# A change to a kernel

A Trainium2 kernel in raw Bass. Each change is traced through the code before it is run; then its result is given, and at the end why.

## The inputs

From the reference program:

~~~python
D_MODEL = 1024
BATCH = 1
SEQ = 512
DEPTH = 2
EPS_RMS = 1e-6
EPS_LN = 1e-5
W_CONV = D_MODEL
CONV_K = 31
W_POOL = D_MODEL
POOL_WINDOWS = (2, 4, 8, 16)
POOL_GROUPS = len(POOL_WINDOWS)
POOL_GW = W_POOL // POOL_GROUPS
W_EVEN_IN = 3 * W_CONV + 2 * W_POOL
W_EVEN_MIX = W_CONV + W_POOL
LRU_HEADS = 12
LRU_HD = 128
W_LRU = LRU_HEADS * LRU_HD
LRU_CONV_K = 4
LRU_C = 8.0
N_EVEN = (DEPTH + 1) // 2
N_ODD = DEPTH // 2
N_A_LAYERS = DEPTH // 2
N_B_LAYERS = DEPTH - N_A_LAYERS
SSM_GROUP = 16
SSM_GROUPS = D_MODEL // SSM_GROUP
SSM_STATE = 64
SSM_CHUNK = 128
DT_MIN = 1e-3
DT_MAX = 1e-1
HEAD_DIM = 64
N_HEADS = D_MODEL // HEAD_DIM
N_KV_HEADS = N_HEADS // 4
GQA_GROUP = N_HEADS // N_KV_HEADS
WINDOW = 128
ATTN_BLOCK = 128
ROPE_THETA = 500000.0
ROT_DIM = HEAD_DIM // 4
D_FF = 4 * D_MODEL
PLE_DIM = 256
RMS_EPS = 1e-6
NEG_INF = -1e30
_drawn_inputs = setup_inputs
def setup_inputs(seed=0):
    out = dict(first_inputs(seed))
    for name, value in second_inputs(seed + 1).items():
        if name != "x":
            out[name + "_2"] = value
    return out
def setup_inputs(seed=0):
    import zlib
    import numpy as np
    out = dict(_drawn_inputs(seed))
    spreads = {}
    factors = {'norm_even': 4.147,
     'conv_a_b': 8.0,
     'ln_a_g': 8.0,
     'ln_a_b': 8.0,
     'pool_b': 8.0,
     'norm_odd': 6.184,
     'b_rg': 8.0,
     'b_ig': 8.0,
     'norm_mix_2': 6.611,
     'ssm_lambda_re_2': 64.0,
     'ssm_log_dt_2': 2.714,
     'ssm_b_re_2': 3.684,
     'ssm_b_im_2': 3.704,
     'ssm_c_re_2': 3.753,
     'ssm_c_im_2': 3.718,
     'kv_norm_2': 8.0,
     'attn_sinks_2': 24.665,
     'norm_ple_2': 8.0,
     'norm_final_2': 7.99}
    for name, (base, spread) in spreads.items():
        noise = np.random.default_rng([zlib.crc32(name.encode()), seed]).standard_normal(out[name].shape)
        drawn = base * np.exp(spread * noise) if base else spread * noise
        out[name] = __import__('jax').numpy.asarray(drawn.astype(out[name].dtype))
    for name, factor in factors.items():
        out[name] = (out[name] * factor).astype(out[name].dtype)
    return out
~~~

## The kernel

This version passes the check below. Parts that the changes do not touch are left out, as marked.

~~~python
import itertools
import math
from collections import deque
from contextlib import ExitStack
import numpy as np
import concourse.bass as bass
from concourse import mybir
F32 = mybir.dt.float32
F32R = mybir.dt.float32r
ALU = mybir.AluOpType
ACT = mybir.ActivationFunctionType
AX = mybir.AxisListType
T = 512
# ... lines 14 to 48 left out
ODD_UNIT = {
    "X": lambda h: ("in_odd", 0, h), "R": lambda g: ("rgig", 0, g), "G": lambda h: ("in_odd", 0, 12 + h),
    "O": lambda n: ("out_odd", 0, n), "Q": lambda n: ("out_odd4", 0, n),
# ... lines 52 to 67 left out
ORDER = ([EVEN_UNIT[k](c) for k, c in EVEN] + [ODD_UNIT[k](c) for k, c in ODD]
         + [("glu", 0, n + 8 * (1 - g)) for n in range(8) for g in range(2)]
         + [("proj0", 0, h) for h in range(2)] + mlp_units(0) + [("gate0", 0, n) for n in range(8)]
         + att_units() + mlp_units(1) + [("gate1", 0, n) for n in range(8)])
IDX = {what: i for i, what in enumerate(ORDER)}
# ... lines 73 to 84 left out
    def inc(self, name, key, by=1):
        s = self.sem(name)
        self.count[name] += by
        assert (name, key) not in self.value, (name, key)
        self.value[name, key] = self.count[name]
        return s, by
    def at(self, name, key):
        s = self.sem(name)
        assert self.known is None or (name, key) in self.known, (name, key)
        return s, self.known[name, key] if self.known else 1
class Banks:
    def __init__(self, aps):
        self.queue, self.bank = deque((ap, None) for ap in aps), {}
    def take(self, key, freed_by):
        ap, before = self.queue.popleft()
        self.queue.append((ap, freed_by if isinstance(freed_by, tuple) else (freed_by, key)))
        self.bank[key] = ap
        return ap, before
    def add(self, ap, before):
        self.queue.append((ap, before))
def program(nc, ctx, known, D):
    m = Signals(nc, ctx, known)
    inc, at = m.inc, m.at
# ... lines 108 to 120 left out
    SM = sb("SM", [128, 16])
# ... lines 122 to 130 left out
    ACC = sb("ACC", [128, T])
# ... lines 132 to 136 left out
    banks = Banks(psum[:6])
# ... lines 138 to 193 left out
    Q = sb("Q", [128, 8, T], F32, sub)
# ... lines 195 to 207 left out
    def tmp(i):
        return TMP[:, i, 0:T]
# ... lines 210 to 224 left out
    def lo_of(i):
        return "w_lo0" if i == 0 else "w_lo"
# ... lines 227 to 235 left out
    def weights(i):
        return WH[:, i % NS, :], WL[:, i % NS, :]
    def mm3(pe, out, wh, wl, xh, xl, start, stop):
        pe.matmul(out, wh, xh, start=start, stop=False)
        pe.matmul(out, wl, xh, start=False, stop=False)
        return pe.matmul(out, wh, xl, start=False, stop=stop)
    def linear(pe, what, xh, xl, chunks, freed_by, ready=None, between={}):
        i = IDX[what]
        wh, wl = weights(i)
        b, before = banks.take(what, freed_by)
        if before:
            pe.wait_ge(*at(*before))
        pe.wait_ge(*at("w_lo" if ready else "w_hi", i))
        chunks = list(chunks)
        ws = {c: slice(n * 128, n * 128 + 128) for n, c in enumerate(chunks)}
        def product(w, x, c, start=False, stop=False):
            return pe.matmul(b[:, :], w[:, ws[c]], x[:, c, :], start=start, stop=stop)
        for n, c in enumerate(chunks):
            if ready:
                pe.wait_ge(*at("x_hi", (ready, c)))
            product(wh, xh, c, start=n == 0)
            if ready:
                product(wl, xh, c)
            else:
                product(wh, xl, c)
            if n in between:
                between[n]()
        if not ready:
            pe.wait_ge(*at("w_lo", i))
        for c in chunks:
            if ready:
                pe.wait_ge(*at("x_lo", (ready, c)))
                last = product(wh, xl, c, stop=c == chunks[-1])
            else:
                last = product(wl, xh, c, stop=c == chunks[-1])
        last.then_inc(*inc("unit", what))
    FIRST = ("hh0 hh1 hl0 hh2 hh3 lh0 lh1 hh4 lh2 hl1 hh5 lh3 hl2 hh6 lh4 hl3 hh7 lh5 hl4 lh6 lh7 hl5 hl6 hl7").split()
    def first_unit(pe, what):
        wh, wl = weights(0)
        b, _ = banks.take(what, "evac_d")
        pe.wait_ge(*at("w_hi", 0))
        for n, p in enumerate(FIRST):
            c = int(p[2])
            ws = slice(128 * c, 128 * c + 128)
# ... lines 280 to 285 left out
            last = pe.matmul(b[:, :], wl[:, ws] if p[0] == "l" else wh[:, ws], (P0l if p[1] == "l" else P0h)[:, c, :],
# ... lines 287 to 291 left out
    def acc2(k):
        return tmp(ACC2.get(k, 8))
    def square(act, k, c, src, fast=False):
        step = 2 if fast else 1
        dst = ACC[:, :] if c == 0 else acc2(k) if fast and c == 1 else tmp(c % 2)
# ... lines 297 to 300 left out
        act.activation(dst, src, ACT.Square).then_inc(*inc("sq", (k, c)))
    def add_square(pool, k, c, fast=False):
# ... lines 303 to 305 left out
        pool.wait_ge(*at("sq", (k, c)))
        if c > step:
            pool.wait_ge(*at("acc", (k, c - step)))
        pool.tensor_tensor(ACC[:, :], ACC[:, :], tmp(c % 2), ALU.add).then_inc(*inc("acc", (k, c)))
    def add_square2(dve, k, c):
        dve.wait_ge(*at("sq", (k, c)))
        if c > 3:
            dve.wait_ge(*at("acc2", (k, c - 2)))
        dve.tensor_tensor(acc2(k), acc2(k), tmp(1), ALU.add).then_inc(*inc("acc2", (k, c)))
    def stat_sums(pe, k, fast=False, pool=banks):
        b, before = pool.take(("sums", k), "stat_ms")
# ... lines 317 to 321 left out
        sums = [ACC[:, :], acc2(k)] if fast else [ACC[:, :]]
        for j in range(4):
            for i, x in enumerate(sums):
                last = pe.matmul(b[:, j:j + 1], x[:, j * 128:j * 128 + 128], MEAN[:, 0:1],
                                 start=i == 0, stop=i == len(sums) - 1)
        last.then_inc(*inc("stat_sums", k))
    def stat_mean(dve, k, eps=1e-6):
        dve.wait_ge(*at("stat_sums", k))
        dve.tensor_scalar(SM[:, 4:8], banks.bank["sums", k][:, 0:4], eps, None, ALU.add).then_inc(
            *inc("stat_ms", ("sums", k)))
    def stat_root(pool, k):
        pool.wait_ge(*at("stat_ms", ("sums", k)))
        pool.tensor_tensor(SM[:, 8:12], SM[:, 4:8], SM[:, 0:4], ALU.pow).then_inc(*inc("stat_root", k))
    def stat_spread(pe, k, pool=banks):
        b, before = pool.take(("spread", k), "ln_n" if k == "ln" else "rs")
        if before:
            pe.wait_ge(*at(*before))
        pe.wait_ge(*at("stat_root", k))
        for j in range(4):
            last = pe.transpose(b[:, j * 128:j * 128 + 128], SM[:, 8 + j:9 + j].to_broadcast([128, 128]), ident)
        last.then_inc(*inc("stat_spread", k))
    NORMS = ["even", "ln", "odd", "final", "mix", "mlp0", "ple0", "att", "mlp1", "ple1", "out"]
    def rs(k):
        return RS[:, NORMS.index(k) % 2, :]
    def stat_copy(act, k):
        act.wait_ge(*at("stat_spread", k))
        act.activation(rs(k), banks.bank["spread", k][:, :], ACT.Copy).then_inc(*inc("rs", ("spread", k)))
    def scaled(dve, out, what, k):
        dve.wait_ge(*at("unit", what))
        dve.wait_ge(*at("rs", ("spread", k)))
        return dve.tensor_tensor(out, banks.bank[what][:, :], rs(k), ALU.mult)
# ... lines 353 to 360 left out
    def add_to_h(dve, what, n, key, before=None):
# ... lines 362 to 380 left out
    def pe_even(pe):
# ... lines 382 to 384 left out
        for n, (kind, c) in enumerate(EVEN):
# ... lines 386 to 388 left out
            elif kind in "GABFS":
                linear(pe, what, P0h, P0l, range(8), "evac_d", None,
                       {0: lambda: stat_sums(pe, "even"), 6: lambda: spread_even(pe)} if n == 3 else {})
            elif kind == "P":
                i = IDX[what]
                wh, wl = weights(i)
                pe.wait_ge(*at("w_lo", i))
                for g in range(2):
                    for j in range(2):
                        o = 4 * c + 2 * g + j
                        b, before = banks.take(("yb", o), "evac_d")
                        pe.wait_ge(*at(*before))
                        for kc in range(2):
                            ws = slice(((g * 2 + kc) * 2 + j) * 128, ((g * 2 + kc) * 2 + j) * 128 + 128)
                            x = 4 * c + 2 * g + kc
                            pe.wait_ge(*at("d_lo", x))
                            last = mm3(pe, b[:, :], wh[:, ws], wl[:, ws], E2h[:, x, :], E2l[:, x, :], kc == 0, kc == 1)
# ... lines 406 to 409 left out
            elif kind == "K":
                linear(pe, what, E1h, E1l, range(8), "h", "yb" if c == 0 else None,
                       {2: {4: lambda: ln_mean(pe)},
                        4: {1: lambda: stat_sums(pe, "ln", True), 7: lambda: stat_spread(pe, "ln")}}.get(c, {}))
            else:
                linear(pe, what, E2h, E2l, range(8), "h", "ya" if c == 0 else None)
    def ln_mean(pe):
        b, before = banks.take("mean", "ln_sub")
# ... lines 418 to 423 left out
    def act_even(act):
        act.wait_ge(*at("const_d", 0))
        act.activation(SM[:, 12:13], SM2[:, 0:1], ACT.Exp)
# ... lines 427 to 443 left out
        act.activation(SM[:, 13:14], SM2[:, 0:1], ACT.Tanh, scale=0.5)
# ... lines 445 to 458 left out
    def conv_first(act, p):
        for c in (2 * p, 2 * p + 1):
            act.wait_ge(*at("evac_d", ("in_even", 0, c)))
# ... lines 462 to 466 left out
    def act_even_follow(act, n, s):
        kind, c = EVEN[n]
        what = even_what(n)
        if kind == "G" and s == 0:
            act.wait_ge(*at("evac_d", what))
            act.activation(tmp(2 + c % 2), tmp(2 + c % 2), ACT.Tanh, scale=0.5).then_inc(*inc("glu_tanh", c))
# ... lines 473 to 475 left out
        elif kind == "S" and s == 0:
            act.wait_ge(*at("evac_d", what))
            act.activation(E1hf[:, c, :], E1hf[:, c, :], ACT.Silu).then_inc(*inc("b_silu", c))
        elif kind == "P" and s == 1:
            for o in range(4 * c, 4 * c + 4):
                act.wait_ge(*at("evac_d", ("yb", o)))
                split_hi(act, "yb", o, E1h[:, o, :], E1lf[:, o, :], vec("pool_scale", o))
        elif kind == "F" and s == 0:
            act.wait_ge(*at("evac_d", what))
# ... lines 485 to 521 left out
    def dve_even(dve):
# ... lines 523 to 526 left out
        dve.memset(SM[:, 0:4], -0.5).then_inc(*inc("const_d", 0))
# ... lines 528 to 554 left out
    def dve_even_follow(dve, n, s, parameters):
        kind, c = EVEN[n]
        what = even_what(n)
        if kind == "G" and s == 0:
            if c > 1:
                dve.wait_ge(*at("evac_d", ("in_even", 0, c - 2)))
            scaled(dve, tmp(2 + c % 2), what, "even").then_inc(*inc("evac_d", what))
        elif kind == "A" and s == 0:
            dve.wait_ge(*at("unit", what))
            dve.wait_ge(*at("glu_sig", c))
            dve.tensor_tensor(chunk(c), banks.bank[what][:, :], tmp(2 + c % 2), ALU.mult).then_inc(*inc("evac_d", what))
        elif kind == "B" and s == 0:
# ... lines 567 to 570 left out
            scaled(dve, TMP[:, 4 + c % 2, 16:16 + T], what, "even").then_inc(*inc("evac_d", what))
# ... lines 572 to 576 left out
        elif kind == "S" and s == 0:
            scaled(dve, E1hf[:, c, :], what, "even").then_inc(*inc("evac_d", what))
        elif kind == "P" and s == 0:
            for o in range(4 * c, 4 * c + 4):
                dve.wait_ge(*at("unit", what if o % 4 == 3 else ("yb", o)))
                dve.wait_ge(*at("b_silu", o))
                dve.scalar_tensor_tensor(E1lf[:, o, :], banks.bank["yb", o][:, :], vec("pool_b", o), E1hf[:, o, :],
                                         ALU.add, ALU.mult).then_inc(*inc("evac_d", ("yb", o)))
# ... lines 585 to 587 left out
        elif kind == "F" and s == 0:
            scaled(dve, AG[:, c, :], what, "even").then_inc(*inc("evac_d", what))
# ... lines 590 to 629 left out
    def pool_even(pool):
# ... lines 631 to 639 left out
        stat_root(pool, "even")
        lows(pool, 5)
        pool.memset(TMP[:, 4:8, 0:16], 0.0).then_inc(*inc("win_zero", 0))
        for n in range(len(EVEN) + 3):
            for s in (3, 2, 1, 0):
                if s == 0 and n < len(EVEN):
                    if EVEN[n] == ("K", 1):
                        conv_sums(pool, 3)
                    elif EVEN[n] == ("K", 2):
                        for i in range(8):
                            add_square(pool, "ln", i, True)
                        stat_root(pool, "ln")
# ... lines 652 to 663 left out
    def pool_even_follow(pool, n, s):
        kind, c = EVEN[n]
        what = even_what(n)
        if kind == "G" and s == 0:
            pool.wait_ge(*at("glu_tanh", c))
            t = tmp(2 + c % 2)
            pool.tensor_scalar(t, t, 0.5, 0.5, ALU.mult, ALU.add).then_inc(*inc("glu_half", c))
            pool.wait_ge(*at("glu_half", c))
            pool.wait_ge(*at("rs", ("spread", "even")))
            pool.tensor_tensor(t, t, rs("even"), ALU.mult).then_inc(*inc("glu_sig", c))
        elif kind == "B" and s == 0:
            g = c // 2
            src = 4 + c % 2
            pool.wait_ge(*at("evac_d", what))
# ... lines 678 to 701 left out
    rbanks.bank = banks.bank
    def pe_odd(pe):
        for _ in range(2):
            rbanks.queue.append(banks.queue.popleft())
        for n, (kind, c) in enumerate(ODD):
            what = odd_what(n)
            i = IDX[what]
            wh, wl = weights(i)
# ... lines 710 to 715 left out
            elif kind == "R":
                pe.wait_ge(*at("w_lo", i))
                for h in range(4 * c, 4 * c + 4):
                    pe.wait_ge(*at("x_lo", ("xc", h)))
                    for j, r in enumerate("ri"):
                        b, before = rbanks.take((r, h), "evac_a")
                        pe.wait_ge(*at(*before))
                        ws = slice((h % 4) * 256 + 128 * j, (h % 4) * 256 + 128 * j + 128)
                        last = mm3(pe, b[:, :], wh[:, ws], wl[:, ws], Yh[:, h, :], Yl[:, h, :], True, True)
                        last.then_inc(*inc("unit", what if (h % 4, j) == (3, 1) else (r, h)))
            else:
# ... lines 727 to 731 left out
                pe.wait_ge(*at("w_lo", i))
                for j in range(2):
                    b, before = banks.take(("q4", 2 * c + j), "h")
                    pe.wait_ge(*at(*before))
                    for kc in range(4):
                        if n == len(ODD) - 4 and j == 0:
                            pe.wait_ge(*at("x_lo", ("y", 8 + kc)))
                        ws = slice((4 * j + kc) * 128, (4 * j + kc) * 128 + 128)
                        last = mm3(pe, b[:, :], wh[:, ws], wl[:, ws], Yh[:, 8 + kc, :], Yl[:, 8 + kc, :], kc == 0, kc == 3)
# ... lines 741 to 743 left out
            if (kind, c) == ("X", 0):
                stat_sums(pe, "odd", pool=rbanks)
# ... lines 746 to 749 left out
    def lru_t(h):
        return tmp(2 + h % 4)
    def lru_s(h):
        return tmp((0, 1, 6, 7)[h % 4])
# ... lines 754 to 764 left out
    def xc(h):
        return XC[0][:, h % 8, :] if h % 8 < 7 else tmp(8)
# ... lines 767 to 772 left out
    def act_odd(act):
        for n in range(len(ODD) + 3):
            for s, i in late(n):
                act_last(act, i, s)
            if n >= len(ODD):
                continue
# ... lines 779 to 814 left out
            elif (kind, c) in (("X", 2), ("X", 9), ("G", 5)):
                act.activation(SM[:, 12 + c % 2:13 + c % 2], SM2[:, 0:1], ACT.Sigmoid)
# ... lines 817 to 845 left out
    def act_last(act, n, s):
# ... lines 847 to 854 left out
        elif kind == "Q" and s == 0:
            for i in (2 * c, 2 * c + 1):
# ... lines 857 to 859 left out
                act.activation(sq_buf(i), H[:, i, :], ACT.Square).then_inc(*inc("sq", ("final", i)))
# ... lines 861 to 921 left out
    def dve_last(dve, n, s):
        kind, c = ODD[n]
        what = odd_what(n)
# ... lines 925 to 932 left out
        elif kind == "Q" and s == 0:
# ... lines 934 to 954 left out
    def pool_odd(pool):
        pool.wait_ge(*at("unit", ("out_even", 0, 7)))
        pool.memset(XP[:, :, 0:3], 0.0).then_inc(*inc("xp_zero", 0))
        for n in range(len(ODD)):
# ... lines 959 to 965 left out
            if n == 0:
                stat_root(pool, "odd")
# ... lines 968 to 981 left out
            if ODD[n] in (("Q", 1), ("Q", 2)):
# ... lines 983 to 1096 left out
        tt(sw(4), sw(4), sw(0), ALU.mult, name="coef")
        yield
    def dve_b(dve, r):
        br, bi = v3(SPT[:, SC["br"]:SC["br"] + 512]), v3(SPT[:, SC["bi"]:SC["bi"] + 512])
        x, y, op = ((br, bi, ALU.subtract), (bi, br, ALU.add))[r]
        u0, u1 = v3(tmp(8)), v3(ACC[:, :])
# ... lines 1103 to 1156 left out
    def act_b(act):
        act.wait_ge(*at("bx_zero", 0))
        act.wait_ge(*at("bb", 1))
        for r in range(2):
            for par in range(2):
                ps = slice(64 * par, 64 * par + 64)
# ... lines 1163 to 1212 left out
    def act_pad(act, kind, q):
# ... lines 1214 to 1219 left out
        for r in range(2):
            act.wait_ge(*at(f"{kind}_sum", (q, r)))
            for par in range(2):
                ps = slice(64 * par, 64 * par + 64)
# ... lines 1224 to 1229 left out
    def sq_buf(i):
        return (tmp(0), tmp(1), tmp(8), ACC[:, :])[i % 4]
    def pe_square_sums(pe, chunks):
        for c in chunks:
            if c == 0:
                _, before = banks.take(("sums", "final"), "stat_ms")
                pe.wait_ge(*at(*before))
            b = banks.bank["sums", "final"]
            pe.wait_ge(*at("sq", ("final", c)))
# ... lines 1239 to 1241 left out
            last.then_inc(*(inc("stat_sums", "final") if c == 7 else inc("sq_mm", c)))
    def pe_norms(pe):
        b, before = banks.take(("spread", "mix"), "rs")
        pe.wait_ge(*at(*before))
        pe.wait_ge(*at("stat_root", "mix"))
# ... lines 1247 to 1249 left out
        b, before = banks.take(("spread", "final"), "rs")
        pe.wait_ge(*at(*before))
        pe.wait_ge(*at("stat_root", "final"))
# ... lines 1253 to 1255 left out
    def dve_norms(dve):
        b = banks.bank["sums", "final"]
        dve.wait_ge(*at("stat_sums", "final"))
        dve.tensor_scalar(SM2[:, 8:12], b[:, 0:8:2], 1e-6, None, ALU.add).then_inc(*inc("first_ms", 0))
        dve.wait_ge(*at("first_ms", 0))
        dve.scalar_tensor_tensor(SM2[:, 12:16], SM2[:, 8:12], 1e-6, b[:, 1:8:2], ALU.mult, ALU.add).then_inc(
            *inc("stat_ms", ("sums", "final")))
    def pool_norms(pool):
        pool.wait_ge(*at("stat_ms", ("sums", "final")))
        pool.tensor_tensor(SM2[:, 20:24], SM2[:, 12:16], SM2[:, 4:8], ALU.pow).then_inc(*inc("stat_root", "mix"))
        pool.tensor_tensor(SM2[:, 16:20], SM2[:, 8:12], SM2[:, 0:4], ALU.pow).then_inc(*inc("stat_root", "final"))
    def u_buf(q):
        return tmp(q % 2).rearrange("p (j c) -> p j c", j=4)
    def steps(ap):
        return ap.rearrange("p (c j) -> p c j", j=4)
    def u_part(q):
        return tmp(8) if q % 2 else ACC[:, :]
    def pool_u(pool, q):
        pool.wait_ge(*at("rs", ("spread", "mix")))
        if q > 3:
            pool.wait_ge(*at("u_made", q - 2))
        pool.tensor_tensor(u_part(q), H[:, q, :], rs("mix"), ALU.mult).then_inc(*inc("u_part", q))
# ... lines 1278 to 1288 left out
    def dve_root_steps(dve):
        dve.wait_ge(*at("stat_root", "mix"))
# ... lines 1291 to 1294 left out
    def pe_steps_root(pe):
        b, before = banks.take("rs4", ("u4_d", 1))
# ... lines 1297 to 1346 left out
    def pe_transposes(pe, q):
        pe.wait_ge(*at("px", q))
        for r in range(2):
            b, before = banks.take(("mt", q, r), "mt")
# ... lines 1351 to 1361 left out
    def pe_toeplitz(pe, q):
        z = q % 3
        b, before = banks.take(("tt", q), "tt_copy")
# ... lines 1365 to 1389 left out
    def pe_v(pe, q):
        for r in range(2):
            b, before = vbanks.take(("v", q, r), "state")
# ... lines 1393 to 1413 left out
    def dve_turn_in(dve, q):
        c, s = (t[:, q, :, :].rearrange("p g c -> p (g c)") for t in (COS, SIN))
        vr, vi = (banks.bank["v", q, r][:, :] for r in range(2))
        t0, t1 = tmp(2), tmp(3)
# ... lines 1418 to 1457 left out
    def pe_y(pe, q):
        z = q % 3
        b, before = ybanks.take(("y", q), "gelu")
# ... lines 1461 to 1483 left out
    vbanks.bank = ybanks.bank = banks.bank
# ... lines 1485 to 1572 left out
    def pe_glu_start(pe, chunks):
        for what in GLU[:3]:
            i = IDX[what]
            wh, wl = weights(i)
            if chunks[0] == 0:
                _, before = banks.take(what, "evac_a" if what[2] > 7 else "evac_d")
                pe.wait_ge(*at(*before))
                pe.wait_ge(*at("w_lo", i))
            b = banks.bank[what]
            for c in chunks:
                pe.wait_ge(*at("g_lo7" if c == 7 else "g_lo", ("g", c)))
                ws = slice(128 * c, 128 * c + 128)
                last = mm3(pe, b[:, :], wh[:, ws], wl[:, ws], P0h[:, c, :], P0l[:, c, :], c == 0, c == 7)
            if chunks[-1] == 7:
                last.then_inc(*inc("unit", what))
    def pe_glu(pe):
        pe_glu_start(pe, range(7, 8))
        for what in GLU[3:]:
            linear(pe, what, P0h, P0l, range(8), "evac_a" if what[2] > 7 else "evac_d")
    def act_glu(act):
        for n in range(9):
            if n < 8:
# ... lines 1595 to 1599 left out
                act.activation(tmp(2 + n % 2), banks.bank[gate][:, :], ACT.Sigmoid).then_inc(*inc("evac_a", gate))
# ... lines 1601 to 1603 left out
    def dve_glu(dve):
        for n in range(9):
            if n < 8:
                value = ("glu", 0, n)
                s = tmp(2 + n % 2)
                if n == 0:
                    dve.wait_ge(*at("rs", ("spread", "final")))
                    dve.wait_ge(*at("u_part", 7))
                dve.scalar_tensor_tensor(H[:, n, :], H[:, n, :], vec("final_norm", n), rs("final"), ALU.mult,
# ... lines 1613 to 1615 left out
                dve.tensor_tensor(s, s, banks.bank[value][:, :], ALU.mult).then_inc(*inc("evac_d", value))
                dve.wait_ge(*at("evac_d", value))
# ... lines 1618 to 1630 left out
    def p_buf(l, kc):
        return PB[:, kc, :] if l else tmp(4 + kc)
# ... lines 1633 to 1641 left out
    def pe_proj(pe, l, h, pool=banks):
        what = (f"proj{l}", 0, h)
        wh, wl = weights(IDX[what])
        xh, xl = p_split(l, 0)
        pe.wait_ge(*at("w_lo", IDX[what]))
        for n in range(4):
            c = 4 * h + n
            b, before = pool.take(("pj", l, c), "evac_a")
            pe.wait_ge(*at(*before))
            for kc in range(2):
                if h == 0 and n == 0:
                    pe.wait_ge(*at("x_lo", (("p", l), kc)))
                ws = slice((n * 2 + kc) * 128, (n * 2 + kc) * 128 + 128)
                pe.matmul(b[:, :], wh[:, ws], xh[:, kc, :], start=kc == 0, stop=False)
                yield
                pe.matmul(b[:, :], wl[:, ws], xh[:, kc, :], start=False, stop=False)
                yield
                last = pe.matmul(b[:, :], wh[:, ws], xl[:, kc, :], start=False, stop=kc == 1)
# ... lines 1660 to 1670 left out
        return (R2h, R2l) if q % 2 else (P1h, P1l)
    def mlp_norm(l):
        return (P0h, P0l) if l else (P1h, P1l)
    def mlp_tmp(q, c):
        return tmp(2 + c % 4)
    def pe_mlp(pe, l):
        k = f"mlp{l}"
        for part, q in MLP:
            for c in range(8):
                what = (f"{part}{l}", 0, 8 * q + c) if part == "up" else (f"down{l}", q, c)
                if part == "up":
                    linear(pe, what, *mlp_norm(l), range(8), "evac_d", k if (q, c) == (0, 0) else None)
                else:
                    linear(pe, what, *mlp_split(l, q), range(8), "h", (f"hidden{l}", q) if c == 0 else None)
                if (part, q, c) == ("up", 0, 0):
                    stat_sums(pe, k)
                elif (part, q, c) == ("up", 0, 1):
                    stat_spread(pe, k)
    def act_mlp(act, l):
        k = f"mlp{l}"
        for part, q in MLP:
            for c in range(8):
                what = (f"{part}{l}", 0, 8 * q + c) if part == "up" else (f"down{l}", q, c)
                highs(act, IDX[what] + 4)
                if part == "up":
                    if (q, c) == (0, 0):
                        continue
                    if (q, c) == (0, 1):
                        stat_copy(act, k)
                        act_hidden(act, l, q, 0)
                    act_hidden(act, l, q, c)
                elif q == 3:
                    norm_in_act(act, f"ple{l}", c, [(f"ple{l}", mlp_norm(l)[0], vec("norm_ple", 8 * l + c))], what)
    def act_hidden(act, l, q, c):
        s = mlp_tmp(q, c)
        act.wait_ge(*at("evac_d", (f"up{l}", 0, 8 * q + c)))
        act.activation(mlp_split(l, q)[0][:, c, :], s, ACT.Square)
        act.activation(s, s, ACT.Square).then_inc(*inc("x_hi", ((f"hidden{l}", q), c)))
    def dve_hidden(dve, l, q, c):
        what = (f"up{l}", 0, 8 * q + c)
        dve.wait_ge(*at("unit", what))
        dve.wait_ge(*at("rs", ("spread", f"mlp{l}")))
        dve.scalar_tensor_tensor(mlp_tmp(q, c), banks.bank[what][:, :], 0.0, rs(f"mlp{l}"), ALU.max,
                                 ALU.mult).then_inc(*inc("evac_d", what))
    def dve_hidden_lo(dve, l, q, c):
        xh, xl = mlp_split(l, q)
        split_lo(dve, (f"hidden{l}", q), c, xl[:, c, :], mlp_tmp(q, c), xh[:, c, :])
    def dve_mlp(dve, l):
        for part, q in MLP:
            for c in range(9):
                if part == "up":
                    if (q, c) == (0, 0):
                        stat_mean(dve, f"mlp{l}")
                        continue
                    if (q, c) == (0, 1):
                        dve_hidden(dve, l, q, 0)
                    if c < 8:
                        dve_hidden(dve, l, q, c)
                    if c > 0:
                        dve_hidden_lo(dve, l, q, c - 1)
                else:
                    if c < 8:
                        n = (f"down{l}", q - 1, c) if q else (("wo", 0, c) if l else ("glu", c))
                        add_to_h(dve, (f"down{l}", q, c), c, (f"down{l}", q, c), n)
                    if q == 3 and c > 0:
                        xh, xl = mlp_norm(l)
                        split_lo_scaled(dve, f"ple{l}", c - 1, xl[:, c - 1, :], H[:, c - 1, :],
                                        vec("norm_ple", 8 * l + c - 1), xh[:, c - 1, :])
    def pool_mlp(pool, l):
        for part, q in MLP:
            for c in range(8):
                what = (f"{part}{l}", 0, 8 * q + c) if part == "up" else (f"down{l}", q, c)
                lows(pool, IDX[what] + 4)
                if (part, q, c) == ("up", 0, 0):
                    stat_root(pool, f"mlp{l}")
                elif part == "down" and q == 3:
# ... lines 1747 to 1757 stand in the diff
        return banks.bank[f"gate{l}", 0, c][:, :]
    def act_ple(act):
        for n in range(8):
            if n == 0:
                highs(act, IDX[("gate0", 0, n)] + 4)
                continue
            if n == 1:
                stat_copy(act, "ple0")
                act_ple_gate(act, 0, 0)
            act_ple_gate(act, 0, n)
            highs(act, IDX[("gate0", 0, n)] + 4)
            for c in [0, 1] if n == 1 else [n]:
                norm_in_act(act, "att", c, ple_outs(c), ("ple", 0, c))
    def act_last_ple(act):
        for n in range(8):
            if n == 0:
                highs(act, IDX[("gate1", 0, n)] + 4)
                continue
            if n == 1:
                stat_copy(act, "ple1")
                act_ple_gate(act, 1, 0)
            if n == 7:
                act_last_halves(act)
                continue
            act_ple_gate(act, 1, n)
            highs(act, IDX[("gate1", 0, n)] + 4)
            for c in [0, 1] if n == 1 else [n]:
                act_last_chunk(act, c)
    def act_last_chunk(act, c):
        act.wait_ge(*at("h", ("ple", 1, c)))
        square(act, "out", c, H[:, c, :])
        act.activation(PJ[:, c, :], H[:, c, :], ACT.Copy, scale=vec("norm_final", c)).then_inc(*inc("weighted", c))
    def half(t):
        return slice(256 * t, 256 * t + 256)
    def act_last_halves(act):
        b = tmp(2)
# ... lines 1794 to 1800 stand in the diff
                act.wait_ge(*at("h", ("last", 0)))
                act.wait_ge(*at("acc", ("out", 5)))
            act.activation(tmp(1)[:, half(t)], H[:, 7, half(t)], ACT.Square).then_inc(*inc("sq", ("last", t)))
            act.activation(PJ[:, 7, half(t)], H[:, 7, half(t)], ACT.Copy, scale=vec("norm_final", 7)).then_inc(
# ... lines 1805 to 1817 stand in the diff
            dve.tensor_tensor(H[:, 7, half(t)], H[:, 7, half(t)], b[:, half(t)], ALU.add).then_inc(
                *(inc("h", ("ple", 1, 7)) if t else inc("h", ("last", 0))))
    def act_ple_gate(act, l, n):
        act.wait_ge(*at("evac_d", (f"gate{l}", 0, n)))
        act.activation(ple_bank(l, n), ple_bank(l, n), ACT.Sigmoid).then_inc(*inc("ple_sig", (l, n)))
    def dve_ple_sum(dve, l, c):
        s = ple_bank(l, c)
        dve.wait_ge(*at("ple_sig", (l, c)))
        dve.wait_ge(*at("evac_a", ("pj", l, c)))
        dve.tensor_tensor(s, s, PJ[:, c, :], ALU.mult).then_inc(*inc("ple_y", (l, c)))
        dve.wait_ge(*at("ple_y", (l, c)))
        dve.wait_ge(*at("h", (f"down{l}", 3, c)))
        dve.tensor_tensor(H[:, c, :], H[:, c, :], s, ALU.add).then_inc(*inc("h", ("ple", l, c)))
    def dve_kv(dve, c):
        split_lo_scaled(dve, "kv", c, P2l[:, c, :], H[:, c, :], vec("kv_norm", c), P2h[:, c, :])
    def dve_q_in(dve, chunks):
        for c in chunks:
            split_lo_scaled(dve, "att", c, P0l[:, c, :], H[:, c, :], vec("norm_mix", 8 + c), P0h[:, c, :])
    def dve_ple(dve):
        stat_mean(dve, "ple0")
        for c in range(8):
            if c != 1:
                scaled(dve, ple_bank(0, c), ("gate0", 0, c), "ple0").then_inc(*inc("evac_d", ("gate0", 0, c)))
            if c == 0:
                scaled(dve, ple_bank(0, 1), ("gate0", 0, 1), "ple0").then_inc(*inc("evac_d", ("gate0", 0, 1)))
            if c > 1:
                dve_kv(dve, c - 1)
            dve_ple_sum(dve, 0, c)
            if c == 1:
                dve_kv(dve, 0)
            if c in (2, 3, 4):
                dve_q_in(dve, [c - 2])
        dve_kv(dve, 7)
    def dve_last_ple(dve):
        stat_mean(dve, "ple1")
        for c in range(8):
            if c == 7:
                dve_last_halves(dve)
                continue
            if c != 1:
                scaled(dve, ple_bank(1, c), ("gate1", 0, c), "ple1").then_inc(*inc("evac_d", ("gate1", 0, c)))
            if c == 0:
                scaled(dve, ple_bank(1, 1), ("gate1", 0, 1), "ple1").then_inc(*inc("evac_d", ("gate1", 0, 1)))
            dve_ple_sum(dve, 1, c)
    def pool_ple(pool, l):
        for n in range(9):
            if n < 8:
                lows(pool, IDX[(f"gate{l}", 0, n)] + 4)
                if n == 0:
                    stat_root(pool, f"ple{l}")
            if l == 0 and n < 8:
                add_square(pool, "att", n)
            elif l and n < 7:
                add_square(pool, "out", n)
    ROPE_SWAP = [8, 9, 10, 11, 12, 13, 14, 15, 0, 1, 2, 3, 4, 5, 6, 7] + list(range(16, 32))
    def rope_buf(key):
        return tmp(2 * key[1]) if key[0] == "k" else RP[:, key[1] % 2, :]
    def rope_what(key):
        return ("wk" if key[0] == "k" else "wq", 0, key[1])
    def rope_out(key):
        return KT[:, key[1], :] if key[0] == "k" else Q[:, key[1], :]
    def dve_rope_tables(dve):
        dve.wait_ge(*at("ld_rope", 0))
        dve.wait_ge(*at("rs", ("spread", "att")))
        for j in range(2):
            dve.tensor_tensor(RO[:, j, :], RO[:, j, :], rs("att"), ALU.mult).then_inc(*inc("rope_rs", j))
    def dve_rope(dve, key):
        what = rope_what(key)
        b = banks.bank[what][:, :]
        dve.wait_ge(*at("unit", what))
        if key == ("k", 0):
            dve.wait_ge(*at("rope_rs", 1))
        if key[0] == "q" and key[1] < 2:
            dve.wait_ge(*at("unit", ("wv", 0, 1)))
        dve.tensor_tensor(rope_buf(key), b, RO[:, 0, :], ALU.mult).then_inc(*inc("rope_m", ("cos", key)))
        dve.wait_ge(*at("rope_m", ("cos", key)))
# ... lines 1894 to 1897 left out
        dve.tensor_tensor(rope_out(key), rope_buf(key), b, ALU.add).then_inc(*inc("evac_d", what))
    def pe_values(pe, hf):
        what = ("wv", 0, hf)
        wh, wl = weights(IDX[what])
        pe.wait_ge(*at("w_lo", IDX[what]))
        for tb in range(4):
            if hf == 0:
                _, before = banks.take(("v", tb), "evac_a")
                pe.wait_ge(*at(*before))
            o = banks.bank["v", tb][:, 0:256]
            for kc in range(4):
                c = 4 * hf + kc
                ts, ws = slice(128 * tb, 128 * tb + 128), slice(256 * kc, 256 * kc + 256)
                pe.matmul(o, P2h[:, c, ts], wh[:, ws], start=c == 0, stop=False)
                pe.matmul(o, P2h[:, c, ts], wl[:, ws], start=False, stop=False)
                last = pe.matmul(o, P2l[:, c, ts], wh[:, ws], start=False, stop=c == 7)
# ... lines 1914 to 1926 left out
    HALF = [slice(0, 64), slice(64, 128)]
    def pe_scores(pe, n):
        a, c0, blk, k0, nk = place(n)
        ks = slice(128 * blk - 128 + k0, 128 * blk + 128)
        bs = []
        for hf in range(2):
            b, before = banks.take(("s", n, hf), "att_s")
            pe.wait_ge(*at(*before))
            bs.append(b)
        pe.wait_ge(*at("evac_d", ("wq", 0, c0 + 1)))
        for j in range(2):
            for hf, p_ in enumerate(HALF):
                last = pe.matmul(bs[hf][:, 256 * j:256 * j + nk], Q[p_, c0 + j, 128 * blk:128 * blk + 128],
# ... lines 1940 to 1992 left out
    def wt_buf(n, hf):
        return tmp(6 + hf)
    def pe_weights(pe, n):
        for hf in halves(n):
            b, before = banks.take(("wt", n, hf), "evac_a")
# ... lines 1998 to 2009 left out
    def pe_out(pe, n):
        a, c0, blk, k0, nk = place(n)
        b, before = banks.take(("o", n), "x_lo")
# ... lines 2013 to 2022 left out
    def out_parts(n):
        a, c0, blk, k0, nk = place(n)
        cs, ts = slice(c0, c0 + 2), slice(128 * blk, 128 * blk + 128)
# ... lines 2026 to 2033 left out
    def pe_att(pe):
        linear(pe, ("wk", 0, 0), P2h, P2l, range(8), "evac_d", "kv")
        stat_sums(pe, "att")
        linear(pe, ("wk", 0, 1), P2h, P2l, range(8), "evac_d")
# ... lines 2038 to 2040 left out
        for n in range(4):
            linear(pe, ("wq", 0, n), P0h, P0l, range(8), "evac_d")
# ... lines 2043 to 2063 left out
    fbanks.bank = banks.bank
# ... lines 2065 to 2071 left out
    def pe_queries(pe, n):
        what = ("wq", 0, n)
        wh, wl = weights(IDX[what])
        b, before = fbanks.take(what, "evac_d")
        pe.wait_ge(*at(*before))
        pe.wait_ge(*at("w_hi", IDX[what]))
        for c in range(8):
            ws = slice(128 * c, 128 * c + 128)
            pe.matmul(b[:, :], wh[:, ws], P0h[:, c, :], start=c == 0, stop=False)
            yield
            pe.matmul(b[:, :], wh[:, ws], P0l[:, c, :], start=False, stop=False)
            yield
        pe.wait_ge(*at("w_lo", IDX[what]))
        for c in range(8):
            last = pe.matmul(b[:, :], wl[:, 128 * c:128 * c + 128], P0h[:, c, :], start=False, stop=c == 7)
# ... lines 2087 to 2089 left out
    def wo_unit(part, n):
        return (part, 0, n // 2) if n % 2 else (part, "half", n // 2)
    def wo_sum(part, n):
        return ("wo", 0, n) if part == "wob" else (part, n)
    def pe_wo(pe, part, j, pool):
        what = (part, 0, j)
        wh, wl = weights(IDX[what])
        first = 4 if part == "wob" else 0
        pe.wait_ge(*at("w_lo", IDX[what]))
        if j == 0:
            pe.wait_ge(*at("x_lo", ("o", 15 if first else 7)))
        for m in range(2):
            n = 2 * j + m
            b, before = pool.take((part, n), ("h", wo_sum(part, n)))
            pe.wait_ge(*at(*before))
            for kc in range(4):
                ws = slice((4 * m + kc) * 128, (4 * m + kc) * 128 + 128)
                pe.matmul(b[:, :], wh[:, ws], P1h[:, first + kc, :], start=kc == 0, stop=False)
                yield
                pe.matmul(b[:, :], wl[:, ws], P1h[:, first + kc, :], start=False, stop=False)
                yield
                last = pe.matmul(b[:, :], wh[:, ws], P1l[:, first + kc, :], start=False, stop=kc == 3)
# ... lines 2112 to 2114 left out
    def dve_wo(dve, part, n):
        dve.wait_ge(*at("unit", wo_unit(part, n)))
        dve.wait_ge(*at("h", wo_sum("woa", n) if part == "wob" else ("ple", 0, n)))
        dve.tensor_tensor(H[:, n, :], H[:, n, :], banks.bank[part, n][:, :], ALU.add).then_inc(
            *inc("h", wo_sum(part, n)))
    def act_att(act):
# ... lines 2121 to 2125 left out
        act.wait_ge(*at("evac_d", ("wk", 0, 1)))
# ... lines 2127 to 2150 left out
    def dve_att(dve):
        dve_q_in(dve, (3, 4))
        stat_mean(dve, "att")
        dve_q_in(dve, (5, 6))
        dve.wait_ge(*at("stat_root", "att"))
        dve.tensor_copy(RK[:, :], SM[:, 8:12]).then_inc(*inc("v_root", 0))
        dve_q_in(dve, [7])
        dve_rope_tables(dve)
        for n in range(2):
            dve_rope(dve, ("k", n))
        for n in range(3):
            dve_rope(dve, ("q", n))
        for n in range(18):
            if n < 16:
                dve_scores(dve, n, 0)
                dve_scores(dve, n, 1)
            if n > 2:
                dve_out(dve, n - 3)
            if n > 11:
                dve_wo(dve, "woa", n - 12)
            if n == 7:
                dve_rope(dve, ("q", ROT_AT[7]))
            if 0 < n < 17:
                dve_sum(dve, n - 1)
            if n < 16:
                dve_maxima(dve, n)
            if n in ROT_AT and n < 7:
                dve_rope(dve, ("q", ROT_AT[n]))
            if n == 4:
                dve_p(dve, 1)
        dve_out(dve, 15)
        dve_wo(dve, "woa", 6)
        dve_wo(dve, "woa", 7)
        for n in range(9):
            if n < 8:
                dve_wo(dve, "wob", n)
            if n > 0:
                split_lo_scaled(dve, "mlp1", n - 1, P0l[:, n - 1, :], H[:, n - 1, :], vec("norm_mlp", 7 + n),
                                P0h[:, n - 1, :])
    def pool_att(pool):
        lows(pool, IDX[("wk", 0, 0)] + 4)
        stat_root(pool, "att")
        lows(pool, IDX[("wv", 0, 0)] + 4)
        for n in range(4):
            lows(pool, IDX[("wq", 0, n)] + 4)
        for n in range(18):
            if 0 < n < 17:
                pool_weights(pool, n - 1)
            if n - 1 in FILLED:
                lows(pool, IDX[FILLED[n - 1]] + 4)
        lows(pool, IDX[("woa", 0, 3)] + 4)
        for n in range(8):
            add_square(pool, "mlp1", n)
            if n in (0, 2, 4, 7):
                lows(pool, IDX[("wob", 0, n // 2)] + 4)
    OUT = {}
    def out_bank(j, half):
        return OUT["out", j, half]
    def pe_turn(pe, c, j):
        pe.wait_ge(*(at("weighted", (7, j // 2)) if c == 7 else at("weighted", c)))
        if ("out", j, c // 4) not in OUT:
            OUT["out", j, c // 4], before = banks.take(("out", j, c // 4), "out")
            pe.wait_ge(*at(*before))
        x = 128 * (c % 4)
        last = pe.transpose(out_bank(j, c // 4)[:, x:x + 128], PJ[:, c, 128 * j:128 * j + 128], ident)
        if c % 4 == 3:
            last.then_inc(*inc("turned", (j, c // 4)))
    def pe_end(pe):
        assert len(banks.queue) == 8
        for t in range(2):
            _, before = banks.take(("sums", ("out", t)), "stat_ms")
            pe.wait_ge(*at(*before))
        def sums(x, t, last=False):
            b = banks.bank["sums", ("out", t)]
            for j in range(2):
                p = pe.matmul(b[:, j:j + 1], x[:, 256 * t + j * 128:256 * t + j * 128 + 128], MEAN[:, 0:1],
                              start=not last and j == 0, stop=last and j == 1)
            return p
# ... lines 2229 to 2247 stand in the diff
            act.wait_ge(*at("turned", (j, 0)))
            act.activation(Q[:, 2 * j, :], out_bank(j, 0)[:, :], ACT.Copy, scale=SM[:, 8 + j:9 + j]).then_inc(*inc("out_a", j))
    def dve_end(dve):
        for t in range(2):
            b = banks.bank["sums", ("out", t)]
# ... lines 2253 to 2262 stand in the diff
            pool.tensor_tensor(SM[:, 8 + 2 * t:10 + 2 * t], SM[:, 4 + 2 * t:6 + 2 * t], SM[:, 0:2], ALU.pow).then_inc(
                *inc("stat_root", ("last", t)))
    def tensor(pe):
        pe.wait_ge(*at("const_d", 0))
        pe_even(pe)
        pe_odd(pe)
        pe_ssm(pe)
        pe_glu(pe)
        for h in range(2):
            for _ in pe_proj(pe, 0, h):
                pass
        pe_mlp(pe, 0)
        pe_ple(pe, 0)
        pe_att(pe)
        pe_mlp(pe, 1)
        pe_ple(pe, 1)
        pe_end(pe)
    def scalar(act):
        act_even(act)
        act_odd(act)
        act_ssm(act)
        act_p(act, 0)
        act_glu(act)
        for h in range(2):
            highs(act, IDX[("proj0", 0, h)] + 4)
            act_proj(act, 0, range(4 * h, 4 * h + 4))
        act_mlp(act, 0)
        act_ple(act)
        act_att(act)
        act_mlp(act, 1)
        act_last_ple(act)
        act_end(act)
    def vector(dve):
        dve_even(dve)
        dve_odd(dve)
        dve_ssm(dve)
        dve_p(dve, 0)
        dve_glu(dve)
        dve_mlp(dve, 0)
        dve_ple(dve)
        dve_att(dve)
        dve_mlp(dve, 1)
        dve_last_ple(dve)
        dve_end(dve)
    def gpsimd(pool):
        pool_even(pool)
        pool_odd(pool)
        pool_ssm(pool)
        pool_glu(pool)
        lows(pool, IDX[("proj0", 0, 1)] + 4)
        pool_mlp(pool, 0)
        pool_ple(pool, 0)
        pool_att(pool)
        pool_mlp(pool, 1)
        pool_ple(pool, 1)
        pool_end(pool)
    def sync(sp):
        sp_start(sp)
        for i in range(NR, len(ORDER)):
            if i not in range(GLU0 + 3, GLU0 + 6):
                fetch(sp, i)
            if i == IDX[("out_even", 1, 7)] + 6:
                sp.wait_ge(*at("unit", ("out_even", 1, 7)))
                sp.dma_start(SPT[:, :], D["ssm"]).then_inc(*inc("ld_ssm", 0, 16))
            elif i in (IDX[("out_odd", 0, 0)] + 5, IDX[("out_odd", 0, 0)] + 6):
                for d in range(2):
                    sp_px_zero(sp, 2 * (i - IDX[("out_odd", 0, 0)] - 5) + d)
            elif i == GLU0 + 1:
                sp_zeros(sp)
            elif i == GLU0 + 2:
                sp_ssm(sp)
            elif i == GLU0 + 5:
                sp.wait_ge(*at("ca", 7))
                for kc in range(2):
                    sp.dma_start(p_buf(0, kc), D["pT"][0][:, kc, :]).then_inc(*inc(f"ld_p{kc}", 0, 16))
# ... lines 2338 to 2343 left out
        for j in range(4):
            sp.wait_ge(*at("out_a", j))
            sp.wait_ge(*at("out_d", j))
            sp.dma_start(D["out"][j], Q[:, 2 * j:2 * j + 2, :]).then_inc(*inc("st_out", j, 16))
# ... lines 2348 to 2355 left out
def matrices(x):
# ... lines 2357 to 2359 left out
    return {
# ... lines 2361 to 2364 left out
        "gate1": x["w_ple_gate_2"][1], "proj0": x["w_ple_proj_2"][0], "proj1": x["w_ple_proj_2"][1],
# ... lines 2366 to 2384 left out
    for i, what in enumerate(order):
# ... lines 2386 to 2488 left out
~~~

## The check

Each version is built for the chip and then run in the instruction-level simulator with its race detector on. The run must end, and the outputs must be finite and agree with the reference within bounds. A version can fail by a data race, a semaphore race, a deadlock, NaN or inf, wrong values, a read of memory that it has not written, or a refusal by the build. The simulator fills memory that was never written with NaN and refuses most reads of bytes that still belong to an earlier tile.

## Change 1, to the kernel above

~~~diff
--- before.py
+++ after.py
@@ -1747,11 +1747,27 @@
                     add_square(pool, f"ple{l}", c)
     def pe_ple(pe, l):
         for n in range(8):
+            if (l, n) == (1, 7):
+                pe_last_unit(pe)
+                continue
             linear(pe, (f"gate{l}", 0, n), *mlp_norm(l), range(8), ("h", ("ple", l, n)), f"ple{l}" if n == 0 else None)
             if n == 0:
                 stat_sums(pe, f"ple{l}")
             elif n == 1:
                 stat_spread(pe, f"ple{l}")
+    def pe_last_unit(pe):
+        what = ("gate1", 0, 7)
+        i = IDX[what]
+        wh, wl = weights(i)
+        xh, xl = mlp_norm(1)
+        b, before = banks.take(what, ("h", ("ple", 1, 7)))
+        pe.wait_ge(*at(*before))
+        pe.wait_ge(*at("w_lo", i))
+        for t in range(2):
+            for c in range(8):
+                ws = slice(128 * c, 128 * c + 128)
+                last = mm3(pe, b[:, half(t)], wh[:, ws], wl[:, ws], xh[:, c, half(t)], xl[:, c, half(t)], c == 0, c == 7)
+            last.then_inc(*inc("unit", what if t else ("gate1", "half", 7)))
     def ple_outs(n):
         return [("kv", P2h, vec("kv_norm", n)), ("att", P0h, vec("norm_mix", 8 + n))]
     def ple_bank(l, c):
@@ -1794,7 +1810,6 @@
         for t in range(2):
             act.wait_ge(*at("evac_d", ("last", t)))
             act.activation(b[:, half(t)], b[:, half(t)], ACT.Sigmoid).then_inc(*inc("ple_sig", ("last", t)))
-        for t in range(2):
             if t:
                 act.wait_ge(*at("h", ("ple", 1, 7)))
             else:
@@ -1805,13 +1820,12 @@
                 *inc("weighted", (7, t)))
     def dve_last_halves(dve):
         b, x, what = tmp(2), ple_bank(1, 7), ("gate1", 0, 7)
-        dve.wait_ge(*at("unit", what))
         dve.wait_ge(*at("rs", ("spread", "ple1")))
-        for t in range(2):
-            dve.tensor_tensor(b[:, half(t)], x[:, half(t)], rs("ple1")[:, half(t)], ALU.mult).then_inc(*inc("evac_d", ("last", t)))
         dve.wait_ge(*at("evac_a", ("pj", 1, 7)))
         dve.wait_ge(*at("h", ("down1", 3, 7)))
         for t in range(2):
+            dve.wait_ge(*at("unit", what if t else ("gate1", "half", 7)))
+            dve.tensor_tensor(b[:, half(t)], x[:, half(t)], rs("ple1")[:, half(t)], ALU.mult).then_inc(*inc("evac_d", ("last", t)))
             dve.wait_ge(*at("ple_sig", ("last", t)))
             dve.tensor_tensor(b[:, half(t)], b[:, half(t)], PJ[:, 7, half(t)], ALU.mult).then_inc(*inc("ple_y", ("last", t)))
             dve.wait_ge(*at("ple_y", ("last", t)))
@@ -2229,19 +2243,11 @@
         pe.wait_ge(*at("acc", ("out", 6)))
         for t in range(2):
             sums(ACC[:, :], t)
-        for j in range(2):
-            for c in range(7):
-                pe_turn(pe, c, j)
-        pe.wait_ge(*at("sq", ("last", 0)))
-        sums(tmp(1), 0, last=True).then_inc(*inc("stat_sums", ("last", 0)))
-        for c in range(7):
-            pe_turn(pe, c, 2)
-        pe.wait_ge(*at("sq", ("last", 1)))
-        sums(tmp(1), 1, last=True).then_inc(*inc("stat_sums", ("last", 1)))
-        for j in range(3):
-            pe_turn(pe, 7, j)
-        for c in range(8):
-            pe_turn(pe, c, 3)
+            pe.wait_ge(*at("sq", ("last", t)))
+            sums(tmp(1), t, last=True).then_inc(*inc("stat_sums", ("last", t)))
+            for j in (2 * t, 2 * t + 1):
+                for c in range(8):
+                    pe_turn(pe, c, j)
     def act_end(act):
         for j in range(4):
             act.wait_ge(*at("stat_root", ("last", j // 2)))
@@ -2253,10 +2259,11 @@
             dve.wait_ge(*at("stat_sums", ("last", t)))
             dve.tensor_scalar(SM[:, 4 + 2 * t:6 + 2 * t], b[:, 0:2], 1e-6, None, ALU.add).then_inc(
                 *inc("stat_ms", ("sums", ("out", t))))
-        for j in range(4):
-            dve.wait_ge(*at("stat_root", ("last", j // 2)))
-            dve.wait_ge(*at("turned", (j, 1)))
-            dve.tensor_scalar(Q[:, 2 * j + 1, :], out_bank(j, 1)[:, :], SM[:, 8 + j:9 + j], None, ALU.mult).then_inc(*inc("out_d", j))
+            for j in (2 * t, 2 * t + 1):
+                dve.wait_ge(*at("stat_root", ("last", t)))
+                dve.wait_ge(*at("turned", (j, 1)))
+                dve.tensor_scalar(Q[:, 2 * j + 1, :], out_bank(j, 1)[:, :], SM[:, 8 + j:9 + j], None, ALU.mult).then_inc(
+                    *inc("out_d", j))
     def pool_end(pool):
         for t in range(2):
             pool.wait_ge(*at("stat_ms", ("sums", ("out", t))))
~~~

### Trace

1. Hunks in order.
 - `pe_ple`: for (l, n) = (1, 7), `pe_last_unit` replaces `linear`. It takes one bank and writes `b[:, half(t)]` for t = 0, 1, with a new "unit" key `("gate1", "half", 7)`.
 - `act_last_halves`: two t loops become one, so sigmoid, square and weighted copy run per half.
 - `dve_last_halves`: the wait on `unit` of the whole unit goes. Each half now waits on its own unit key and multiplies `x[:, half(t)]` by `rs` into `tmp(2)`.
 - `pe_end`: per t, the last sums come first, then the turns of j = 2t and 2t+1.
 - `dve_end`: the `out_d` evacuations move inside the t loop.

2. Arithmetic of `pe_last_unit`. `half(0)` is 0:256 and `half(1)` is 256:512. One bank is 2 KiB, or 512 fp32, so both halves lie in the single `b`. For t = 0, `mm3` issues three matmuls per c with start at c = 0 and stop at c = 7. For t = 1, `start` comes again in the same bank. Could that spoil half 0? The Trainium skill's PSUM page says that `first_mm` clears bits over the bank and leaves the data. Half 0 is already complete and receives no later matmul, so its sums survive. The values are sound.

3. Operands and waits of that unit. `pe.wait_ge(*at("w_lo", i))` is the wait that `linear` uses alone when `ready` is given, ahead of reading both `wh` and `wl`. `xh, xl` come from `mlp_norm(1)`, which is P0h/P0l. Unit n = 0 waited for every chunk's `x_hi` and `x_lo` under `ple1`, earlier on the same PE stream. The bank's `before` is waited on. Nothing here is unwritten.

4. Key bookkeeping. `inc` asserts that each (name, key) is new. The "unit" keys are `("gate1", "half", 7)` for t = 0 and `("gate1", 0, 7)` for t = 1, and `wo_unit` uses "woa" or "wob" as first element. Both increments come from PE matmuls, which complete in program order, so the first value cannot be met by the second half. No semaphore race shows.

5. Does DVE's early read overlap PE's writing? PE, t = 0: `last.then_inc(*inc("unit", ... ("gate1", "half", 7)))`, then at once 24 matmuls into `b[:, 256:512]` with no wait between. DVE, t = 0: `dve.wait_ge(*at("unit", what if t else ("gate1", "half", 7)))`, then `dve.tensor_tensor(b[:, half(t)], x[:, half(t)], ...)`. Here `x = ple_bank(1, 7)` is `banks.bank["gate1", 0, 7][:, :]`, the very bank PE took as `what`. So VectorE reads columns 0:256 in all four quadrants while TensorE writes columns 256:512 of the same bank and quadrants.

6. Is there an order by another route? DVE's other waits before the read are `rs` of ple1, `evac_a` of ("pj", 1, 7) and `h` of ("down1", 3, 7). The first two are ACT signals and the last is an earlier residual signal. The spread of ple1 is issued after gate unit 1, and down1 precedes the gates. None of these is signalled by the matmuls of half 1. The proj1 call site is left out, but its matmuls come through other banks and carry no signal of this unit's t = 1 group. On the PE side, nothing between the t = 0 increment and the t = 1 matmuls waits for DVE. The accesses are unordered.

7. Do disjoint columns save it? The PSUM page says that two different engines on one bank and quadrant at the same time collide even at disjoint columns, that TensorE write against VectorE read is such a pair, and that guarding must go by bank and quadrant rather than by address. In the old text `dve.wait_ge(*at("unit", what))` stood before both reads and ordered them after the last matmul; that line was removed. The half-0 read has no replacement that covers the bank. This is a PSUM bank conflict.

8. `act_last_halves`, cycle check. ACT t = 0 waits on `evac_d` last 0, signals `ple_sig`, then waits on `h` ("last", 0). DVE t = 0 gives `evac_d`, waits on `ple_sig`, multiplies, and adds into H, giving `h` ("last", 0). Trip t = 1 repeats with no backward dependence. `tmp(1)` half 0 is written after `acc` ("out", 5), which ends the pool's read of that slot. PE later reads `tmp(1)` columns 0:256 while ACT writes 256:512. These are SBUF bytes and disjoint, so the order closes.

9. `pe_end` banks. The queue holds 8; sums take 2, and out (0,0) to (2,1) take 6. Out (3,0) and (3,1) reuse the sums banks, waiting on `stat_ms` of t = 0 and t = 1. DVE gives `stat_ms` t = 1 after `out_d` 0 and 1. Those need `turned` (0,1) and (1,1), and `stat_root` t = 0 from the pool. PE has turned j = 0, 1 before it reaches the sums of t = 1, and out (3,1) comes after those sums. No cycle appears. The sums group works as before: the ACC part starts with `start` at j = 0, j = 1 overwrites where bits are clear, and the last part adds.

10. SM columns. The pool's t = 1 write is SM[:, 10:12], while ACT and DVE read SM 8 or 9 for j = 0, 1. DVE's t = 1 write is SM[:, 6:8], while the pool's t = 0 read is 4:6. `weighted` (7, j // 2) covers the half each turn of chunk 7 reads. These places hold.

11. Weighing. The arithmetic, keys and waits elsewhere close. The half-0 read beside half-1 matmuls in one bank is unordered by any printed line, and DVE's read is released exactly when PE goes on into that bank. The race detector should report it before any value is compared. The forecast is a data race by PSUM bank conflict.

Verdict before the run: it fails with a data race (chance of passing: 8 in 100).

### Result

The version failed with a data race.

~~~text
PsumBankConflict: PSUM bank conflict (core 0): DVE READ(B1) and the earlier PE WRITE(B1) both use PSUM bank 1, partitions 0-31, and nothing orders them: the earlier instruction is PE instruction #7521 and engine DVE is only synchronized with PE instructions through #7502.
Prior Instruction I-9111 :  PE Matmult out=[dt.float32@B1_set+256:[[512, 128], [1, 256]]] in=[dt.float32r@P0h_set+3328:[[4096, 128], [1, 256]], dt.float32r@WH_set+1792:[[3072, 128], [1, 128]]] start_tensor_calc=False stop_tensor_calc=False tile_size=(128, 128) tile_position=(0, 0) 
Current Instruction I-14526 : DVE TensorTensor wait:S[unit]>=411 out=[dt.float32@TMP_set+1152:[[5184, 128], [1, 256]]] in=[dt.float32@B1_set:[[512, 128], [1, 256]], dt.float32@RS_set+512:[[1024, 128], [1, 256]]] op=AluOpType.mult  update:S[evac_d]++1
~~~

## Trying a fix

Steps 5 to 7 found this: PE #7502 ends half 0, and #7521, the nineteenth matmul of half 1 (c = 6, `P0h_set+3328`, `B1_set+256`), writes bank 1 beside DVE's read `B1_set`. Giving each half its own bank removes the conflict without stalling PE.

~~~diff
--- before.py
+++ after.py
@@ -1761,12 +1761,13 @@
         wh, wl = weights(i)
         xh, xl = mlp_norm(1)
-        b, before = banks.take(what, ("h", ("ple", 1, 7)))
-        pe.wait_ge(*at(*before))
         pe.wait_ge(*at("w_lo", i))
         for t in range(2):
+            key = what if t else ("gate1", "half", 7)
+            b, before = banks.take(key, ("h", ("ple", 1, 7)))
+            pe.wait_ge(*at(*before))
             for c in range(8):
                 ws = slice(128 * c, 128 * c + 128)
                 last = mm3(pe, b[:, half(t)], wh[:, ws], wl[:, ws], xh[:, c, half(t)], xl[:, c, half(t)], c == 0, c == 7)
-            last.then_inc(*inc("unit", what if t else ("gate1", "half", 7)))
+            last.then_inc(*inc("unit", key))
     def ple_outs(n):
         return [("kv", P2h, vec("kv_norm", n)), ("att", P0h, vec("norm_mix", 8 + n))]
@@ -1820,10 +1821,12 @@
                 *inc("weighted", (7, t)))
     def dve_last_halves(dve):
-        b, x, what = tmp(2), ple_bank(1, 7), ("gate1", 0, 7)
+        b, what = tmp(2), ("gate1", 0, 7)
         dve.wait_ge(*at("rs", ("spread", "ple1")))
         dve.wait_ge(*at("evac_a", ("pj", 1, 7)))
         dve.wait_ge(*at("h", ("down1", 3, 7)))
         for t in range(2):
-            dve.wait_ge(*at("unit", what if t else ("gate1", "half", 7)))
+            key = what if t else ("gate1", "half", 7)
+            x = banks.bank[key]
+            dve.wait_ge(*at("unit", key))
             dve.tensor_tensor(b[:, half(t)], x[:, half(t)], rs("ple1")[:, half(t)], ALU.mult).then_inc(*inc("evac_d", ("last", t)))
             dve.wait_ge(*at("ple_sig", ("last", t)))
~~~

Half 1 now writes another bank than the one DVE reads, and `take` waits until that bank is free. Both banks are released by `h` of ("ple", 1, 7), after both reads. The queue keeps its length, so the assertion of 8 holds. The new risk is the rotation by one bank: the first four output banks likely belong to earlier gates, and the last two output banks of the six wait for a signal already behind `sq` ("last", 1). No cycle is seen. Chance of passing: 88 in 100.

The patched version passed the check.

The pass bears out that a bank per half removes the conflict; the patched version was not run on a chip. The patch cures the fault and keeps PE free of a wait on DVE's read of half 0. Between the halves `pe.wait_ge(*at(*before))` does wait for the earlier holder of the second bank, so the try's "without stalling PE" holds only if that bank is already free. It gives up one more bank for this unit, and half 0's bank stays held until `h` of `("ple", 1, 7)`, later than its own read needs. The first four output banks are those of gate units 3 to 6, as the forecast's "likely" allows.

## Why change 1 failed

The deciding rule, guard PSUM by bank and quadrant and not by address, is in the Trainium skill's PSUM page. The kernel before the change kept to it: `dve.wait_ge(*at("unit", what))` stood before either half was read. A chip would be harmed when the accesses overlap in time: `PSUM_COLLISION`, and colliding reads mostly return wrong data, even at disjoint columns. Not run on a chip.

The trace in hindsight. The forecast before the first run was right, and steps 5 to 7 decided it. The 24 matmuls per half recount as 8·3. Step 6 set aside the proj1 call site, which is left out; the message's synchronization through #7502 confirms that no such line ordered the pair. The pass of the patched version leaves no checker fault in the places of steps 8 to 10, which that version keeps but for the extra bank and the rotation of the banks that follows from it; it says nothing about a chip.

To carry over. When one accumulation unit is split into halves with separate completion signals, check that the halves lie in different PSUM banks or in different 32-partition quadrants, or that a wait orders the read of the first half and the writes of the second, in either direction; disjoint columns of one bank and quadrant do not separate two engines.
